# A change to a kernel

A Trainium2 kernel in raw Bass. Each change is traced through the code before it is run; then its result is given, and at the end why.

## The inputs

From the reference program:

~~~python
D_MODEL = 1024
BATCH = 1
SEQ = 1024
DEPTH = 1
DEC_BATCH = 1
DEC_SEQ = 32
PAST_LEN = 2048
CHUNK = 64
N_META = 16
Q_BLOCK = 128
EPS = 1e-6
NEG = -1e30
MLA_HEADS = 8
QK_NOPE = 64
QK_ROPE = 32
V_DIM = 64
Q_LORA = 256
KV_LORA = 128
ROPE_BASE = 10000.0
ATTN_SCALE = (QK_NOPE + QK_ROPE) ** -0.5
MLA_DIM = MLA_HEADS * V_DIM
MLA_COLS = Q_LORA + KV_LORA + QK_ROPE
RWKV_HEADS = 8
RWKV_HEAD = 64
RWKV_DIM = RWKV_HEADS * RWKV_HEAD
DECAY_LORA = 64
AAA_LORA = 64
GATE_LORA = 128
LNX_EPS = 64e-5
RWKV_COLS = 3 * RWKV_DIM + DECAY_LORA + AAA_LORA + GATE_LORA
IN_COLS = MLA_COLS + RWKV_COLS
MIX_DIM = MLA_DIM + RWKV_DIM
D_FF = -(-8 * D_MODEL // (3 * 256)) * 256
kernel_name = 'hymba_mla_rwkv7_streaming_step'
~~~

The reference program's inputs, by name, type and shape:

~~~text
x_prompt: float32 [1, 1024, 1024]
x_sample: float32 [1, 32, 1024]
cache_kv_latent: float32 [1, 2048, 128]
cache_k_rope: float32 [1, 2048, 32]
state_wkv: float32 [1, 8, 64, 64]
state_shift: float32 [1, 1792]
meta_tokens: float32 [16, 1024]
norm_mix_g: float32 [1024]
w_in: float32 [1024, 2208]
q_norm_g: float32 [256]
w_q_up: float32 [256, 768]
kv_norm_g: float32 [128]
w_kv_up: float32 [128, 1024]
qn_nope_g: float32 [64]
qn_rope_g: float32 [32]
kn_nope_g: float32 [64]
kn_rope_g: float32 [32]
attn_out_g: float32 [512]
mu_shift: float32 [1792]
w0: float32 [512]
w2: float32 [64, 512]
a0: float32 [512]
a2: float32 [64, 512]
g2: float32 [128, 512]
k_k: float32 [512]
k_a: float32 [512]
r_k: float32 [8, 64]
lnx_g: float32 [512]
lnx_b: float32 [512]
w_out: float32 [1024, 1024]
norm_ffn_g: float32 [1024]
w_gate: float32 [1024, 2816]
w_up: float32 [1024, 2816]
w_down: float32 [2816, 1024]
~~~

## The kernel

This version passes the check below. Parts that the changes do not touch are left out, as marked.

~~~python
import numpy as np
from contextlib import ExitStack
import concourse.bass as bass
from concourse import mybir
F32 = mybir.dt.float32
ALU = mybir.AluOpType
ACT = mybir.ActivationFunctionType
AX = mybir.AxisListType
P = 128
D = 1024
KD = D // P
SEQ, META, SAMPLE, PAST = 1024, 16, 32, 2048
CHUNK = 64
TILES = SEQ // P + 1
SAMPLE_ROW = CHUNK
H = 8
NOPE, ROPE, VD = 64, 32, 64
QKD = NOPE + ROPE
QL, KVL = 256, 128
MLA = QL + KVL + ROPE
RW = 512
# ... lines 22 to 28 left out
TOK = SEQ + SAMPLE
# ... lines 30 to 35 left out
DECAY = float(np.exp(np.float64(-0.5)))
ATTN_SCALE = float(QKD) ** -0.5
NEG = -1e30
LEVELS = (2, 4, 8, 16, 32)
VEC = {}
_at = 0
for _n, _w in (("q_norm_g", QL), ("kv_norm_g", KVL), ("kn_rope_g", ROPE), ("qn_nope_g", NOPE), ("qn_rope_g", ROPE),
               ("kn_nope_g", NOPE), ("mu_shift", RCOLS), ("w0", RW), ("a0", RW), ("k_k", RW), ("k_a", RW),
               ("r_k", RW), ("lnx_g", RW), ("lnx_b", RW)):
    VEC[_n] = (_at, _w)
    _at += _w
VECS = _at
CON = {}
_at = 0
for _n, _w in (("ident", P), ("one", 1), ("cum_inc", P), ("cum_exc", P), ("chunk", 2), ("b_mask", 2 * CHUNK),
               ("k_mask", 2 * CHUNK), ("eye", CHUNK), ("first", CHUNK), ("own", 2), ("levels", len(LEVELS) * CHUNK), ("live", 1),
               ("inv3", 3), ("inv24", 24), ("minus_half", 24), ("rope", TILES * 4 * ROPE // 2)):
# ... lines 53 to 55 left out
def constants():
    c = np.zeros((P, CONS), np.float32)
    def put(name, value):
        a, w = CON[name]
        c[:, a:a + w] = np.asarray(value, np.float32).reshape(P, w)
    row = np.arange(P)
    same = row[:, None] // CHUNK == row[None, :] // CHUNK
    put("ident", np.eye(P))
    put("one", np.ones((P, 1)))
    put("cum_inc", np.where(same & (row[:, None] <= row[None, :]), -DECAY, 0.0))
    put("cum_exc", np.where(same & (row[:, None] < row[None, :]), -DECAY, 0.0))
    put("chunk", np.where(row[:, None] // CHUNK == np.arange(2)[None, :], -DECAY, 0.0))
    i, t = (row % CHUNK)[:, None], np.arange(CHUNK)[None, :]
    pair = (i % 2 == 0) & (t == i + 1)
    put("b_mask", np.concatenate([pair, i <= t], 1))
    put("k_mask", np.concatenate([i < t, i <= t], 1))
    put("eye", i == t)
    put("own", row[:, None] // CHUNK == np.arange(2)[None, :])
    put("first", (i % 2 == 1) & (t == i - 1))
    put("levels", np.concatenate([(i // s % 2 == 1) & (t // s == i // s - 1) for s in LEVELS], 1))
    put("live", (row < META) | ((row >= SAMPLE_ROW) & (row < SAMPLE_ROW + SAMPLE)))
    put("inv3", np.broadcast_to([1 / QL, 1 / KVL, 1 / ROPE], (P, 3)))
    put("inv24", np.broadcast_to([1 / NOPE] * 16 + [1 / ROPE] * 8, (P, 24)))
    put("minus_half", np.full((P, 24), -0.5))
    half = ROPE // 2
    inv = np.float32(10000.0) ** (-np.arange(half, dtype=np.float32) / np.float32(half))
    pos = np.zeros((TILES, P), np.float32)
    pos[0, :META] = np.arange(META)
    pos[0, SAMPLE_ROW:SAMPLE_ROW + SAMPLE] = PAST + np.arange(SAMPLE)
    pos[1:] = (META + np.arange(SEQ)).reshape(TILES - 1, P)
    ang = pos.T[:, :, None] * inv[None, None, :]
    cos, sin = np.cos(ang), np.sin(ang)
    put("rope", np.concatenate([cos, cos, sin, -sin], 2).reshape(P, -1))
    return c
def bcast(ap, axis, n):
    shape = list(ap.shape)
    shape.insert(axis, n)
    return ap.unsqueeze(axis).broadcast_to(shape)
def layer_inputs(nc, g, io, phase):
# ... lines 95 to 103 left out
    wq = sb("wq", [P, QL // P, H * QKD])
    wkv = sb("wkv", [P, H * (NOPE + VD)])
    k_new = sb("k_new", [QKD, H, SAMPLE])
    q_new = sb("q_new", [QKD, H, SAMPLE])
    vec = sb("vec", [P, VECS])
# ... lines 109 to 116 left out
    krn = sb("krn", [P, 3, ROPE])
    kr = sb("kr", [P, ROPE])
# ... lines 119 to 123 left out
    g_cols = sb("g_cols", [P, 2])
    g_q = sb("g_q", [P, 1])
    tab_q = sb("tab_q", [P, 2, ROPE])
# ... lines 127 to 134 left out
    qts = area[0:QKD, 1536:2560].rearrange("p (h n) -> p h n", h=H)
    kts = area[0:QKD, 2816:3840].rearrange("p (h n) -> p h n", h=H)
# ... lines 137 to 169 left out
    SS_ = sb("state_s", [P, 4, CHUNK])
    both = psum[:, 512:1536].rearrange("p (a x) -> p a x", a=2)
# ... lines 172 to 174 left out
    CT, HQ, LAST = PAST // P, H * SAMPLE, TILES - 1
    def split(ap, *widths):
        at = [sum(widths[:i]) for i in range(len(widths) + 1)]
        return [ap[:, at[i]:at[i + 1]] for i in range(len(widths))]
    flat = lambda t: t[:, :, :].rearrange("p k n -> p (k n)")
    cT, krc, qa, r8 = split(flat(wsl[0]), CT * P, CT * ROPE, HQ, CT * 8)
    wT, krT, sqa, sqb, qr, ones = split(flat(wsl[1]), H * P, CT // 4 * P, RW, RW, HQ, P)
# ... lines 182 to 184 left out
    cT, krc, r8, wT = (x.rearrange("p (t n) -> p t n", n=n) for x, n in ((cT, P), (krc, ROPE), (r8, 8), (wT, P)))
    krT, cn = krT.rearrange("p (t n) -> p t n", n=P), cn.rearrange("p (t n) -> p t n", n=KVL + 1)
    sqs = [sqa, sqb]
    diag, pcs = (x.rearrange("p (f n) -> p f n", f=2) for x in (diag, pcs))
    sc = area[:, 0:CT * HQ].rearrange("p (t n) -> p t n", n=HQ)
    TOP, SPREAD, MIXED, TURNED, HEADS, OUT = range(1, 7)
    banks_a, banks_b, bank_c = [pb[0], pb[4]], [pb[6], pb[7]], pb[5]
    groups = [(a, min(a + 4, CT + 1)) for a in range(0, CT + 1, 4)]
    def score(a, b):
        return sc[:, a:b, :] if a < CT else sc_new.unsqueeze(1)
    def v_(name):
        a, w = VEC[name]
        return vec[:, a:a + w]
    def c_(name, rows=slice(0, P)):
        a, w = CON[name]
        return con[rows, a:a + w]
    v_rows = io.v.rearrange("t p h d -> (t p) h d")
    ident = c_("ident")
    heads = lambda ap: ap.rearrange("p (h n) -> p h n", h=H)
    eye8 = bcast(c_("eye"), 1, H)
    half = ROPE // 2
    n_lv = len(LEVELS)
    names = """x_in0 x_in1 con_in s_loaded x_squared xs_ok x_scaled ssq_ps mean_ok rstd_ok ip_ps p_ok sh_in
        lat_ssq st3_ms st3_ok lat_ok kr_ok latT_ps latT_ok xl_ok xk_ok xr_ok xv_ok lw_ok sg_e sg_ok loraT_ps loraT_ok lora_ps
        z_ok az_ok z_e a_e sig_ok a_ok up_ps sqk_ok sqq_ok v_ok kr96_ok gate_ok st24_ms st24_ok k96_ok q96_ok kT_ps qT_ps kts_ok qts_ok
        kkr_ok kksq_ok n8_ms n8_ok kk_ok kka_ok keff_ok rk_ok bon_ok cum_ps rR_e kK_e eA_ok kA_ok pc_ok R_ok A_ok B_ok K_ok
        XT_ps XT_act XT_dve G1_ps G2_ps Lraw_ok E_ok D_ok GBm_ok GKm_ok Ls_ok T1_ps T1_ok ED_ps GKV_ps GKV_ok AT_ps AT_ok W_ps W_ok
        SA_ps SA_ok dS_ps S_ok Y_ps bonv_ok yc_ok ysq_ok v8_ms v8_ok gate_ps rw_ok rwT_ps rwT_ok
        st_lat st_kv st_rw st_end init_ok w_sl0 w_sl1 w_sl2 dve_run act_run pool_run dve_once act_once pool_once
        cache_in cnew_in wT_ps wT_ok qn_ps qa_ok qr_ok krT_ps krT_ok kn_ps sq_ok red_ok ms_ok r_ok s_ps
        s1_ok sc_ok ct_ps ct_ok new_ok fill mx_ok end_ps top_ok diag_ok sub_ok e_ok inv_ok pcn_ok pct_ok
        asq_ok am_ok ar_ok as_ok at_ok""".split()
    s = {n: sem(n) for n in names}
    def tab(t):
        a = CON["rope"][0] + t * 2 * ROPE
        return con[:, a:a + 2 * ROPE]
    class Run:
        def __init__(self, engine, name):
            self.e, self.sem, self.n = engine, s[name], 0
        def __call__(self, ins):
            self.n += 1
            ins.then_inc(self.sem, 1)
            self.e.wait_ge(self.sem, self.n)
    def shifted(t):
        return 112 + 48 * t
    block = phase.block()
    @block.sync
    def _(sp):
        sp.dma_start(xt[0][:, :, :], io.x_tiles[0]).then_inc(s["x_in0"], 16)
        sp.dma_start(gmix[:, :], io.g_mix).then_inc(s["con_in"], 16)
        sp.dma_start(con[:, :], io.con).then_inc(s["con_in"], 16)
        for n in range(SLOTS):
            sp.dma_start(wsl[n][:, :, :], io.w_in[n]).then_inc(s[f"w_sl{n}"], 16)
# ... lines 238 to 245 stand in the diff
        def shift(f):
            b = f % 2
            pr, sh = proj[b][:, MLA:], mixed[b]
            sp.wait_ge(s["p_ok"], f * IPC + IPC)
            if f == 0:
                sp.wait_ge(s["init_ok"], 1)
                sp.dma_start(proj[b][P - 1:P, MLA:], proj[b][META - 1:META, MLA:]).then_inc(s["sh_in"], 16)
                for a in (0, CHUNK):
                    sp.dma_start(sh[a + 16:a + CHUNK, :], pr[a + 15:a + CHUNK - 1, :]).then_inc(s["sh_in"], 16)
                    sp.dma_start(sh[a + 1:a + 16, :], pr[a:a + 15, :]).then_inc(s["sh_in"], 16)
                sp.dma_start(sh[CHUNK:CHUNK + 1, :], io.state_shift).then_inc(s["sh_in"], 16)
                sp.dma_start(io.shift_s, pr[SAMPLE_ROW + SAMPLE - 1:SAMPLE_ROW + SAMPLE, :]).then_inc(s["sh_in"], 16)
                return
            if f >= 2:
                sp.wait_ge(s["Y_ps"], f - 1)
                sp.wait_ge(s["bonv_ok"], f - 1)
            sp.wait_ge(s["sh_in"], shifted(f - 1))
            sp.dma_start(sh[16:, :], pr[15:P - 1, :]).then_inc(s["sh_in"], 16)
            sp.dma_start(sh[1:16, :], pr[0:15, :]).then_inc(s["sh_in"], 16)
            sp.dma_start(sh[0:1, :], proj[1 - b][P - 1:P, MLA:]).then_inc(s["sh_in"], 16)
        def sample_loads():
            sp.dma_start(krc, io.cache_kr.rearrange("a n d -> n a d")).then_inc(s["cache_in"], 16)
            for i in range(4):
                sp.dma_start(cT[:, 4 * i:4 * i + 4, :], io.cache_c[4 * i:4 * i + 4].rearrange("a c n -> c a n")
                             ).then_inc(s["cache_in"], 16)
            sp.dma_start(g_at, io.g_attn).then_inc(s["cache_in"], 16)
            sp.wait_ge(s["fill"], 3)
            sp.wait_ge(s["st_lat"], 64)
            sp.dma_start(cn[0:SAMPLE, CT, 0:KVL], io.c_s).then_inc(s["cnew_in"], 16)
        def step(t):
            f = t + 1
            if f < TILES:
                shift(f)
                if f == LAST:
                    sample_loads()
                if f + 2 < TILES:
                    sp.wait_ge(s["ip_ps"], f * IPC + IPC)
                    sp.dma_start(xt[f % 2][:, :, :], io.x_tiles[f + 2]).then_inc(s[f"x_in{f % 2}"], 16)
            if t >= 1:
                store_rw(t - 1)
            if f < TILES:
                sp.wait_ge(s["kr_ok"], f + 1)
                if f == 0:
                    sp.dma_start(io.c_p[0:META, :], lat[0:META, QL:]).then_inc(s["st_lat"], 16)
                    sp.dma_start(io.kr_p[0:META, :], kr[0:META, :]).then_inc(s["st_lat"], 16)
                    sp.dma_start(io.c_s, lat[SAMPLE_ROW:SAMPLE_ROW + SAMPLE, QL:]).then_inc(s["st_lat"], 16)
                    sp.dma_start(io.kr_s, kr[SAMPLE_ROW:SAMPLE_ROW + SAMPLE, :]).then_inc(s["st_lat"], 16)
                else:
                    a = f * P + META - P
                    sp.dma_start(io.c_p[a:a + P, :], lat[:, QL:]).then_inc(s["st_lat"], 16)
                    sp.dma_start(io.kr_p[a:a + P, :], kr[:, :]).then_inc(s["st_lat"], 16)
# ... lines 297 to 312 left out
        for out, S in ((io.wkv_s, SS_), (io.wkv_p, SP_)):
# ... lines 314 to 322 left out
    def _(pe):
# ... lines 324 to 408 left out
        def transposes_k(f):
# ... lines 410 to 414 left out
            for h in range(H):
                last = pe.transpose(pb[4 + h // 4][0:QKD, h % 4 * P:(h % 4 + 1) * P], k96[:, h, :], ident)
            last.then_inc(s["kT_ps"], 1)
        def transposes_q(f):
# ... lines 419 to 421 left out
            for h in range(H):
                last = pe.transpose(pb[6 + h // 4][0:QKD, h % 4 * P:(h % 4 + 1) * P], q96[:, h, :], ident)
# ... lines 424 to 434 left out
        def transposes_x(f):
# ... lines 436 to 438 left out
            for kind, (buf, ok) in enumerate(((aA[f % 2], "A_ok"), (rR, "R_ok"), (aB[f % 2], "B_ok"), (kK[f % 2], "K_ok"))):
# ... lines 440 to 517 left out
        def state_in(t, c):
            S = SS_ if t == 0 and c == 1 else SP_
# ... lines 520 to 525 left out
            else:
                pe.wait_ge(s["init_ok"], 1)
# ... lines 528 to 535 left out
        def state_close(t, c):
            S = SS_ if t == 0 and c == 1 else SP_
# ... lines 538 to 562 left out
        def sample_setup(t, i):
# ... lines 564 to 580 left out
            else:
                pe.wait_ge(s["krT_ok"], 1)
                for h in range(H):
                    w = slice(h * SAMPLE, (h + 1) * SAMPLE)
                    mm(pb[0][:, w], wT[0:NOPE, h, :], q_new[0:NOPE, h, :])
# ... lines 586 to 589 left out
        def sample_keys(t, k):
# ... lines 591 to 600 left out
                pe.wait_ge(s["sq_ok"], k - 1)
            mm(A[:, :], cT[:, k, :], wkv[:, :].rearrange("p (h n) -> p h n", h=H)[:, :, 0:NOPE]).then_inc(s["kn_ps"], 1)
            if k < 2:
                pe.wait_ge(s["D_ok"], LAST * n_lv + 1)
            else:
                pe.wait_ge(s["sc_ok"], k - 1)
            mm(B[:, 0:HQ], cT[:, k, :], qa)
            r = slice(32 * (k % 4), 32 * (k % 4) + 32)
            mm(B[:, HQ:], krT[r, k // 4, :], qr[r, :]).then_inc(s["s_ps"], 1)
            if k % 4 == 3:
                i = k // 4
                if i:
                    pe.wait_ge(s["ct_ok"], i)
                else:
                    pe.wait_ge(s["rwT_ok"], LAST)
                for x in range(4):
                    last = pe.transpose(bank_c[:, x * P:(x + 1) * P], cT[:, 4 * i + x, :], ident)
                last.then_inc(s["ct_ps"], 1)
        def sample_top():
            pe.wait_ge(s["ct_ok"], CT // 4)
            pe.wait_ge(s["mx_ok"], CT + 1)
            for f in range(2):
                last = pe.transpose(bank_c[:, f * P:(f + 1) * P], mx[:, f * P:(f + 1) * P], ident)
            last.then_inc(s["end_ps"], 1)
            pe.wait_ge(s["diag_ok"], 2)
            for f in range(2):
                last = mm(banks_b[0][:, f * P:(f + 1) * P], ones, diag[:, f, :])
            last.then_inc(s["end_ps"], 1)
        def sample_mix():
            pe.wait_ge(s["sq_ok"], CT)
            pe.wait_ge(s["cnew_in"], 16)
            for i, (a, b) in enumerate(groups):
                pe.wait_ge(s["e_ok"], i + 1)
                for k in range(a, b):
                    for f in range(2):
                        last = mm(banks_a[f][:, 0:KVL + 1], score(k, k + 1)[:, 0, f * P:(f + 1) * P], cn[:, k, :], k == 0, k == CT)
            last.then_inc(s["end_ps"], 1)
        def sample_heads():
            pe.wait_ge(s["pcn_ok"], 2)
            for f in range(2):
                last = pe.transpose(bank_c[:, f * P:(f + 1) * P], pcs[:, f, :], ident)
            last.then_inc(s["end_ps"], 1)
            pe.wait_ge(s["pct_ok"], 1)
            for h in range(H):
                last = mm(banks_b[0][0:SAMPLE, h * VD:(h + 1) * VD], pcT[:, h * SAMPLE:(h + 1) * SAMPLE],
                          wkv[:, h * P + NOPE:(h + 1) * P])
            last.then_inc(s["end_ps"], 1)
            pe.wait_ge(s["as_ok"], 1)
            for j in range(4):
                last = pe.transpose(banks_b[1][:, j * SAMPLE:(j + 1) * SAMPLE], at_s[:, j * P:(j + 1) * P], ident[0:SAMPLE, 0:SAMPLE])
            last.then_inc(s["end_ps"], 1)
        pe.wait_ge(s["con_in"], 32)
# ... lines 653 to 659 stand in the diff
        transposes_lat(0)
        F(4)
        transposes_lora(0)
        F(2)
        lora(0)
        F(2)
        up(0)
        F(4)
        F(2)
        transposes_k(0)
        F(2)
        transposes_q(0)
        ssq(2, F)
        F(2)
        cum(0)
        F(2)
        transposes_x(0)
        F(2)
        scores_b(0)
        F.rest()
        scores_k(0)
        for t in range(TILES):
            f = t + 1
            F = Fill(t + 2)
            level_t(t, 0)
            F(2)
            sample_setup(t, 0)
            sample_keys(t, 0)
            level_ed(t, 0)
            sample_keys(t, 1)
            F(2)
            transposes_lat(f)
            level_t(t, 1)
            if t:
                transposes_rw(t - 1)
            F(2)
            sample_setup(t, 1)
            sample_keys(t, 2)
            level_ed(t, 1)
            F(1)
            transposes_lora(f)
            sample_keys(t, 3)
            level_t(t, 2)
            lora(f)
            F(1)
            sample_keys(t, 4)
            level_ed(t, 2)
            up(f)
            sample_setup(t, 2)
            sample_keys(t, 5)
            level_t(t, 3)
            F(2)
# ... lines 712 to 755 left out
    def _(act):
# ... lines 757 to 774 left out
        def squares_lat(f):
# ... lines 776 to 783 left out
            act.activation(junk[:, 0:ROPE], pr[:, QL + KVL:MLA], ACT.Square, accum_out=st3[:, 2:3]).then_inc(s["lat_ssq"], 1)
# ... lines 785 to 795 left out
            if f >= TILES:
                return
            xm = mixed[f % 2]
            act.wait_ge(s["xl_ok"], f + 1)
            run(act.activation(lw[:, 0:LORA], xm[:, 3 * RW:3 * RW + LORA], ACT.Tanh))
            copy(lw[:, LORA:P], xm[:, 3 * RW + LORA:3 * RW + P]).then_inc(s["lw_ok"], 1)
            act.activation(sg, xm[:, 3 * RW + P:], ACT.Tanh, scale=0.5).then_inc(s["sg_e"], 1)
        def lora_out(f):
            if f >= TILES:
                return
            act.wait_ge(s["loraT_ps"], f + 1)
            copy(loraT[f % 2][:, :], pb[6][:, 0:2 * P]).then_inc(s["loraT_ok"], 1)
        def sigmoids(f):
            if f >= TILES:
                return
            act.wait_ge(s["z_ok"], f + 1)
            act.activation(sig[:, :], sig[:, :], ACT.Tanh, scale=0.5).then_inc(s["z_e"], 1)
            act.wait_ge(s["az_ok"], f + 1)
            act.activation(av[:, :], av[:, :], ACT.Tanh, scale=0.5).then_inc(s["a_e"], 1)
        def key_squares(f):
            if f >= TILES:
                return
            act.wait_ge(s["kkr_ok"], f + 1)
            act.activation(tmp[:, :], kk[:, :], ACT.Square).then_inc(s["kksq_ok"], 1)
        def growth(f):
            if f >= TILES:
                return
            act.wait_ge(s["sig_ok"], f + 1)
            act.activation(aA[f % 2][:, :], sig[:, :], ACT.Exp, scale=DECAY).then_inc(s["eA_ok"], 1)
        def up_out(f):
            if f >= TILES:
                return
            act.wait_ge(s["up_ps"], f + 1)
            kv = [four(pb[4 + i][:, :]) for i in range(2)]
            qp = [four(pb[6 + i][:, 0:384]) for i in range(2)]
            run(act.activation(sqk[:, 0:4, :], kv[0][:, :, 0:NOPE], ACT.Square))
            act.activation(sqk[:, 4:8, :], kv[1][:, :, 0:NOPE], ACT.Square).then_inc(s["sqk_ok"], 1)
            run(act.activation(sqq[:, 0:4, :], qp[0], ACT.Square))
            act.activation(sqq[:, 4:8, :], qp[1], ACT.Square).then_inc(s["sqq_ok"], 1)
            run(copy(vst[:, 0:4, :], kv[0][:, :, NOPE:]))
            copy(vst[:, 4:8, :], kv[1][:, :, NOPE:]).then_inc(s["v_ok"], 1)
            act.wait_ge(s["kr_ok"], f + 1)
            copy(k96[:, :, NOPE:], bcast(kr[:, :], 1, H)).then_inc(s["kr96_ok"], 1)
        def keys_out(f):
            if f >= TILES:
                return
            act.wait_ge(s["kT_ps"], f + 1)
            run(copy(kts[:, 0:4, :], four(pb[4][0:QKD, :])))
            copy(kts[:, 4:8, :], four(pb[5][0:QKD, :])).then_inc(s["kts_ok"], 1)
        def queries_out(f):
            if f >= TILES:
                return
# ... lines 848 to 853 stand in the diff
                last.then_inc(s["act_once"], 1)
                act.wait_ge(s["act_once"], 1)
                copy(k_new[:, :, :], kts[:, :, SAMPLE_ROW:SAMPLE_ROW + SAMPLE]).then_inc(s["act_once"], 1)
                last = copy(q_new[:, :, :], qts[:, :, SAMPLE_ROW:SAMPLE_ROW + SAMPLE])
            last.then_inc(s["qts_ok"], 1)
        def decays(f):
            if f >= TILES:
                return
            act.wait_ge(s["cum_ps"], f + 1)
            act.activation(kK[f % 2][:, :], pb[4][:, :], ACT.Exp, scale=-1.0).then_inc(s["kK_e"], 1)
            act.activation(rR[:, :], pb[4][:, :], ACT.Exp).then_inc(s["rR_e"], 1)
            act.activation(pc[f % 2][:, :], pb[6][:, 0:8], ACT.Exp).then_inc(s["pc_ok"], 1)
        def x_out(f):
            if f >= TILES:
                return
            act.wait_ge(s["XT_ps"], f + 1)
            run(copy(XT[:, 0], pb[4][:, :].rearrange("p (a n) -> p a n", a=4)))
            copy(XT[:, 1], pb[5][:, :].rearrange("p (a n) -> p a n", a=4)).then_inc(s["XT_act"], 1)
        def l_out(f):
            if f >= TILES:
                return
            act.wait_ge(s["G1_ps"], f + 1)
            run(copy(Lraw[:, 0::2, :], four(pb[6][:, 0:256])))
            copy(Lraw[:, 1::2, :], four(pb[7][:, 0:256])).then_inc(s["Lraw_ok"], 1)
        def e_out(t, i):
            act.wait_ge(s["ED_ps"], t * n_lv + i + 1)
            copy(by_pair(Em), y_ps).then_inc(s["E_ok"], 1)
        def values_out(t):
            act.wait_ge(s["GKV_ps"], t + 1)
            act.wait_ge(s["ED_ps"], t * n_lv + n_lv)
            copy(GKV[:, :, :], heads(pb[3][:, :])).then_inc(s["GKV_ok"], 1)
        def absorbed(t):
            act.wait_ge(s["AT_ps"], t + 1)
            copy(AT, psum[:, 512:1536].rearrange("p (c x) -> p c x", c=2)[:, :, 0:256].rearrange("p c (j n) -> p c j n", j=4)).then_inc(s["AT_ok"], 1)
        def y_square(t):
            act.wait_ge(s["yc_ok"], t + 1)
            if t:
                act.wait_ge(s["rw_ok"], t)
            act.activation(ysq[:, :], yb[:, :], ACT.Square).then_inc(s["ysq_ok"], 1)
        def gate_out(t):
            act.wait_ge(s["gate_ps"], t + 1)
            act.wait_ge(s["v8_ms"], t + 1)
            copy(ysq[:, :], pb[3][:, :]).then_inc(s["gate_ok"], 1)
        def sample_setup(t, i):
            if t != LAST - 1:
                return
            if i < 2:
                act.wait_ge(s["wT_ps"], i + 1)
                copy(wT[:, 4 * i:4 * i + 4, :], four(pb[0][:, :])).then_inc(s["wT_ok"], 1)
            else:
                act.wait_ge(s["krT_ps"], 1)
                copy(krT, pb[0][:, :].rearrange("p (i n) -> p i n", i=CT // 4)).then_inc(s["krT_ok"], 1)
                for r in (slice(0, 32), slice(64, 96)):
                    copy(qr[r, :], q_new[NOPE:, :, :].rearrange("p h n -> p (h n)")).then_inc(s["qr_ok"], 1)
# ... lines 908 to 920 left out
        def sample_weights():
            for i, (a, b) in enumerate(groups):
# ... lines 923 to 1001 left out
    def _(pool):
        run = Run(pool, "pool_run")
        tt = pool.tensor_tensor
# ... lines 1005 to 1047 left out
        def keys(f):
            if f >= TILES:
                return
            pool.wait_ge(s["xk_ok"], f + 1)
            tt(kk[:, :], mixed[f % 2][:, k_cols], v_("k_k"), ALU.mult).then_inc(s["kkr_ok"], 1)
        def key_norms(f):
            if f >= TILES:
                return
            rsqrt(n8[:, :], n8[:, :], "n8_ok", "n8_ms", f, 8)
        def qk_norms(f):
            if f >= TILES:
                return
            rsqrt(st24[:, :], st24[:, :], "st24_ok", "st24_ms", f, 24)
        def lat_norms(f):
            if f >= TILES:
                return
            rsqrt(st3[:, :], st3[:, :], "st3_ok", "st3_ms", f, 3)
        def products(f):
            if f >= TILES:
                return
            xm = mixed[f % 2]
            pool.wait_ge(s["a_ok"], f + 1)
            pool.wait_ge(s["kk_ok"], f + 1)
            pool.wait_ge(s["keff_ok"], f + 1)
            tt(av[:, :], av[:, :], kk[:, :], ALU.mult).then_inc(s["kka_ok"], 1)
            pool.wait_ge(s["xr_ok"], f + 1)
            run(tt(tmp[:, :], xm[:, r_cols], v_("r_k"), ALU.mult))
            tt(tmp[:, :], tmp[:, :], keff[:, :], ALU.mult).then_inc(s["rk_ok"], 1)
        def receptance(f):
            if f >= TILES:
                return
            pool.wait_ge(s["A_ok"], f + 1)
            tt(rR[:, :], rR[:, :], mixed[f % 2][:, r_cols], ALU.mult).then_inc(s["R_ok"], 1)
        def bonus(t):
            pool.wait_ge(s["bon_ok"], t + 1)
            if t:
                pool.wait_ge(s["rw_ok"], t)
            run(tt(heads(bv[:, :]), heads(mixed[t % 2][:, v_cols]), bcast(b8[t % 2][:, :], 2, CHUNK), ALU.mult))
            tt(bv[:, :], bv[:, :], v_("lnx_b"), ALU.add).then_inc(s["bonv_ok"], 1)
        def sample_fill(t):
            if t != LAST - 1:
                return
            pool.wait_ge(s["ip_ps"], TILES * IPC)
            pool.memset(cn[:, CT, :], 0.0).then_inc(s["fill"], 1)
            pool.memset(ones, 1.0).then_inc(s["fill"], 1)
            pool.wait_ge(s["fill"], 2)
            pool.memset(cn[:, :, KVL:], 1.0).then_inc(s["fill"], 1)
        def sample_norms(t, first, n):
            if t != LAST:
                return
            for k in range(first, first + n):
                pool.wait_ge(s["ms_ok"], k + 1)
                tt(r8[:, k, :], r8[:, k, :], c_("minus_half")[:, 0:8], ALU.pow).then_inc(s["r_ok"], 1)
# ... lines 1101 to 1112 stand in the diff
        keys(0)
        key_norms(0)
        mixes_v(0)
        qk_norms(0)
        products(0)
        pool.wait_ge(s["p_ok"], IPC)
        square_x(2)
        row_factor(2)
        receptance(0)
        level_mask(0, 0)
        level_mask(0, 1)
        for t in range(TILES):
            f = t + 1
            sample_fill(t)
            lat_norms(f)
            level_mask(t, 2)
            sample_norms(t, 0, 2)
            mixes_r(f)
            level_mask(t, 3)
            sample_norms(t, 2, 2)
            keys(f)
            mixes_v(f)
            level_mask(t, 4)
            key_norms(f)
            qk_norms(f)
            products(f)
            square_x(t + 3)
            bonus(t)
            sample_norms(t, 4, 12)
            receptance(f)
            row_factor(t + 3)
            level_mask(f, 0)
            level_mask(f, 1)
            rsqrt(v8[:, :], v8[:, :], "v8_ok", "v8_ms", t, 8)
        pool.wait_ge(s["am_ok"], 1)
        tt(norm[0:SAMPLE, :], norm[0:SAMPLE, :], c_("minus_half")[0:SAMPLE, 0:1], ALU.pow).then_inc(s["ar_ok"], 1)
    @block.vector
    def _(dve):
        run = Run(dve, "dve_run")
        tt, ts, stt = dve.tensor_tensor, dve.tensor_scalar, dve.scalar_tensor_tensor
        red = lambda out, in_: dve.tensor_reduce(out, in_, AX.X, ALU.add)
        four = lambda bank: bank.rearrange("p (h n) -> p h n", h=4)
        def named(ins, name, value):
            ins.then_inc(s[name], 1)
            dve.wait_ge(s[name], value)
        def x_sum(p):
            if p >= TILES:
                return
            dve.wait_ge(s["x_squared"], p + 1)
            if p:
                dve.wait_ge(s["ssq_ps"], p)
            red(xs[:, :], xsq[:, :, :].rearrange("p k n -> p n k")).then_inc(s["xs_ok"], 1)
# ... lines 1165 to 1186 left out
        def rope_key(f):
# ... lines 1188 to 1192 left out
            run(tt(krn[:, 1, :], krn[:, 0, :], tb[:, 0:ROPE], ALU.mult))
            run(tt(krn[:, 2, :], krn[:, 0, :], tb[:, ROPE:], ALU.mult))
# ... lines 1195 to 1226 left out
        def rates(f):
# ... lines 1228 to 1231 left out
            if f == 0:
                last.then_inc(s["dve_once"], 1)
                dve.wait_ge(s["dve_once"], 2)
# ... lines 1235 to 1238 left out
        def qk_sums(f):
# ... lines 1240 to 1244 left out
            run(red(st24[:, 8:16], sqq[:, :, 0:NOPE]))
            run(red(st24[:, 16:24], sqq[:, :, NOPE:]))
# ... lines 1247 to 1258 left out
        def keys(f):
# ... lines 1260 to 1264 left out
            run(tt(k96[:, 0:4, 0:NOPE], kv[0][:, :, 0:NOPE], bcast(st24[:, 0:4], 2, NOPE), ALU.mult))
            named(tt(k96[:, 4:8, 0:NOPE], kv[1][:, :, 0:NOPE], bcast(st24[:, 4:8], 2, NOPE), ALU.mult), "k96_ok", f + 1)
        def queries(f):
# ... lines 1268 to 1270 left out
            for i in range(2):
                run(tt(q96[:, 4 * i:4 * i + 4, 0:NOPE], qp[i][:, :, 0:NOPE], bcast(st24[:, 8 + 4 * i:12 + 4 * i], 2, NOPE), ALU.mult))
                run(tt(q96[:, 4 * i:4 * i + 4, NOPE:], qp[i][:, :, NOPE:], bcast(st24[:, 16 + 4 * i:20 + 4 * i], 2, ROPE), ALU.mult))
            rot = q96[:, :, NOPE:]
# ... lines 1275 to 1284 left out
        def decayed_bk(f):
# ... lines 1286 to 1289 left out
            if f == 0:
                ts(kK[b][:, :], kK[b][:, :], c_("live"), None, ALU.mult).then_inc(s["dve_once"], 1)
                dve.wait_ge(s["dve_once"], 3)
# ... lines 1293 to 1341 left out
        def state_out(t, c):
            S = SS_ if t == 0 and c == 1 else SP_
# ... lines 1344 to 1368 left out
        def sample_setup(t):
            if t != LAST - 1:
                return
            dve.wait_ge(s["ip_ps"], TILES * IPC)
            for r in (slice(32, 64), slice(96, 128)):
                dve.tensor_copy(qr[r, :], q_new[NOPE:, :, :].rearrange("p h n -> p (h n)")).then_inc(s["qr_ok"], 1)
            named(dve.memset(sc_new, NEG), "new_ok", 1)
            dve.wait_ge(s["qn_ps"], 1)
            dve.tensor_copy(qa, pb[0][:, 0:HQ]).then_inc(s["qa_ok"], 1)
            named(dve.tensor_copy(sc_new[0:SAMPLE, :], pb[0][0:SAMPLE, HQ:]), "new_ok", 2)
            named(dve.tensor_copy(mx, sc_new), "mx_ok", 1)
        def sample_scores(t, k):
            if t != LAST:
                return
            if k < CT:
                if k == 0:
                    dve.wait_ge(s["st_kv"], kv_stored(TILES))
                dve.wait_ge(s["sq_ok"], k + 1)
                named(red(r8[:, k, :], heads(sqs[k % 2])), "red_ok", k + 1)
                ts(r8[:, k, :], r8[:, k, :], 1.0 / NOPE, EPS, ALU.mult, ALU.add).then_inc(s["ms_ok"], 1)
            if k:
                k, B = k - 1, banks_b[(k - 1) % 2]
                dve.wait_ge(s["s_ps"], k + 1)
                dve.wait_ge(s["r_ok"], k + 1)
                named(tt(heads(sc[:, k, :]), heads(B[:, 0:HQ]), bcast(r8[:, k, :], 2, SAMPLE), ALU.mult), "s1_ok", k + 1)
                named(tt(sc[:, k, :], sc[:, k, :], B[:, HQ:], ALU.add), "sc_ok", k + 1)
                named(tt(mx, mx, sc[:, k, :], ALU.max), "mx_ok", k + 2)
        def sample_top():
            dve.wait_ge(s["end_ps"], TOP)
            named(dve.tensor_reduce(top, bank_c[:, 0:2 * P].rearrange("p (f n) -> p f n", f=2), AX.X, ALU.max), "top_ok", 1)
            for f in range(2):
                ts(diag[:, f, :], ident, top[:, f:f + 1], None, ALU.mult).then_inc(s["diag_ok"], 1)
        def sample_weights():
            dve.wait_ge(s["end_ps"], SPREAD)
            for a, b in groups:
                tt(score(a, b), score(a, b), bcast(banks_b[0][:, 0:HQ], 1, b - a), ALU.subtract).then_inc(s["sub_ok"], 1)
        def sample_heads():
            dve.wait_ge(s["end_ps"], MIXED)
            for f in range(2):
                dve.reciprocal(inv[:, f:f + 1], banks_a[f][:, KVL:KVL + 1]).then_inc(s["inv_ok"], 1)
            dve.wait_ge(s["inv_ok"], 2)
            for f in range(2):
                ts(pcs[:, f, :], banks_a[f][:, 0:KVL], inv[:, f:f + 1], None, ALU.mult).then_inc(s["pcn_ok"], 1)
            dve.wait_ge(s["end_ps"], TURNED)
            dve.tensor_copy(pcT, bank_c[:, 0:HQ]).then_inc(s["pct_ok"], 1)
            dve.wait_ge(s["asq_ok"], 1)
            ts(norm[0:SAMPLE, :], norm[0:SAMPLE, :], 1.0 / MLA_OUT, EPS, ALU.mult, ALU.add).then_inc(s["am_ok"], 1)
            dve.wait_ge(s["ar_ok"], 1)
            ts(at_s, banks_b[0][0:SAMPLE, :], norm[0:SAMPLE, 0:1], None, ALU.mult).then_inc(s["as_ok"], 1)
            dve.wait_ge(s["end_ps"], OUT)
            dve.wait_ge(s["cache_in"], 96)
            tt(g.mix_s[:, :, :], banks_b[1][:, 0:P].rearrange("p (j n) -> p j n", j=4), bcast(g_at, 2, SAMPLE), ALU.mult
               ).then_inc(s["at_ok"], 1)
# ... lines 1422 to 1429 stand in the diff
        lats(0)
        rope_key(0)
        mix_lora(0)
        mix_key(0)
        lora_add(0)
        key_norm(0)
        rates(0)
        qk_sums(0)
        key_mods(0)
        keys(0)
        queries(0)
        x_sum(2)
        row_mean(2)
        decayed_a(0)
        decayed_bk(0)
        bonus_sum(0)
        x_out(0)
        masks_b(0)
        masks_k(0)
        for t in range(TILES):
            f = t + 1
            level_t(t, 0)
            sample_scores(t, 0)
            lat_means(f)
            if t:
                y_out(t - 1)
            lats(f)
            level_d(t, 0)
            sample_scores(t, 1)
            rope_key(f)
            level_t(t, 1)
            sample_scores(t, 2)
            mix_lora(f)
            level_d(t, 1)
            sample_scores(t, 3)
            mix_key(f)
            level_t(t, 2)
            sample_scores(t, 4)
            lora_add(f)
            level_d(t, 2)
            sample_scores(t, 5)
            key_norm(f)
            rates(f)
            level_t(t, 3)
            sample_scores(t, 6)
            qk_sums(f)
            level_d(t, 3)
            sample_scores(t, 7)
            key_mods(f)
            level_t(t, 4)
            sample_scores(t, 8)
            keys(f)
# ... lines 1482 to 1510 left out
def prompt_attention(nc, g, io, phase):
# ... lines 1512 to 1518 left out
    at = [sum(SEQ - q for q in first[:k]) for k in range(TILES + 1)]
# ... lines 1520 to 1529 left out
    ones = sb("ones", [P, P])
    g_attn = sb("g_attn", [P, 4])
    ident = con[:, CON["ident"][0]:CON["ident"][0] + P]
    one = con[:, CON["one"][0]:CON["one"][0] + 1]
# ... lines 1534 to 1539 left out
    through = [max(u for u, (kt, _, _) in enumerate(units_b) if kt <= k) + 1 for k in range(TILES)]
# ... lines 1541 to 1571 left out
    def _(sp):
        def load_qk(head):
            b = head % 4
            sp.dma_start(qT[b][0:QKD, :], io.qT[:, head, :]).then_inc(s[f"qk_in{b}"], 16)
            sp.dma_start(kT[b][0:QKD, :], io.kT[:, head, :]).then_inc(s[f"qk_in{b}"], 16)
# ... lines 1577 to 1599 left out
    def _(pe):
        def maxima(head):
            b = head % 4
            pe.wait_ge(s[f"qk_in{b}"], head // 4 * 32 + 32)
            for u, (t, _, x, y, _) in enumerate(units_a):
# ... lines 1605 to 1609 left out
                pe.matmul(bank(pos)[:, 0:y - x], qT[b][0:QKD, t * P:(t + 1) * P], kT[b][0:QKD, x:y], start=True, stop=True
# ... lines 1611 to 1620 left out
        def weights(head):
            b = head % 4
            pe.wait_ge(s["r_ok"], head * NR + NR)
            for u, (k, x, y) in enumerate(units_b):
# ... lines 1625 to 1645 left out
        def sums(pair):
            pe.wait_ge(s["ones_ok"], 1)
            pe.wait_ge(s["tot_ok"], 2 * pair + 2)
            for half in range(2):
                pe.wait_ge(s["raw_ok"], 2 * pair + half + 1)
                for a in range(2):
                    last = pe.matmul(pb[6 + half][64 * a:64 * a + 64, :], ones[:, 0:64], tot[a][:, half * HALF:half * HALF + HALF],
# ... lines 1653 to 1676 left out
        for t in range(QT_N):
            pe.wait_ge(s["diag_ok"], t + 1)
            last = pe.matmul(pb[6 + t // 4][:, t % 4 * P:(t % 4 + 1) * P], ones[:, :], diag[:, t, :], start=True, stop=True)
# ... lines 1680 to 1682 left out
    def _(act):
        def rows(head):
            for u in range(NR):
                act.wait_ge(s["r_ps"], head * NR + u + 1)
                act.activation(qT[head % 4][QKD:QKD + 1, u * 512:(u + 1) * 512], bank(pos_r(head, u))[0:1, :], ACT.Copy
                               ).then_inc(s["r_ok"], 1)
        def weights(head):
            p = pT[head % 2]
            for u, (k, x, y) in enumerate(units_b):
# ... lines 1692 to 1694 left out
                if x == first[k]:
                    steps = [80] if k == 0 else [16, 80] if k < QT_N else [16]
                    parts = [(x + CHUNK * i, x + CHUNK * i + CHUNK, n) for i, n in enumerate(steps)]
# ... lines 1698 to 1729 left out
    def _(pool):
# ... lines 1731 to 1763 left out
        for b in range(4):
            fix(qT[b][QKD:P, :], 0.0)
            fix(kT[b][QKD:P, :], 0.0)
            fix(kT[b][QKD:QKD + 1, :], 1.0)
# ... lines 1768 to 1770 left out
        pool.memset(ones[:, :], 1.0).then_inc(s["ones_ok"], 1)
# ... lines 1772 to 1781 left out
    def _(dve):
        def maxima(head):
            for u, (t, slot, x, y, end) in enumerate(units_a):
# ... lines 1785 to 1822 left out
def tail(nc, g, io, phase):
# ... lines 1824 to 1840 left out
    ones = hid_[:, 6 * TOK:6 * TOK + P]
# ... lines 1842 to 1872 left out
    def _(sp):
# ... lines 1874 to 1896 left out
        for n, (nh, j) in enumerate(DOWN):
# ... lines 1898 to 1938 left out
    def _(pe):
# ... lines 1940 to 1949 left out
        def row_sums():
            pe.wait_ge(s["acc_ok"], KD)
            for t, w in enumerate(width):
                last = pe.matmul(pb[6][0:w, t:t + 1], acc[:, t * P:t * P + w], ones[:, 0:1], start=True, stop=True)
            last.then_inc(s["ssq_ps"], 1)
        def row_factors():
            pe.wait_ge(s["diag_ok"], TT_)
            for t, w in enumerate(width):
                last = pe.matmul(pb[4 + t // 4][:, t % 4 * P:t % 4 * P + w], ones[0:w, :], diag[0:w, t, 0:w], start=True, stop=True)
# ... lines 1959 to 2010 left out
        for n, (nh, j) in enumerate(DOWN):
# ... lines 2012 to 2085 left out
        tt = pool.tensor_tensor
# ... lines 2087 to 2120 left out
    def _(dve):
        tt, stt = dve.tensor_tensor, dve.scalar_tensor_tensor
# ... lines 2123 to 2126 left out
        dve.memset(ones, 1.0).then_inc(s["zero"], 1)
# ... lines 2128 to 2208 left out
        for n, (nh, j) in enumerate(DOWN):
# ... lines 2210 to 2258 left out
    def __exit__(self, *a):
        return self.ctx.__exit__(*a)
    def sb(self, name, shape):
        return self.ctx.enter_context(self.nc.sbuf_tensor(name, shape, F32))
    def block(self):
        return self.ctx.enter_context(self.nc.Block())
class Shared:
    pass
def nc_bank_run(g, first, n):
    return g.psum[:, 512 * first:512 * (first + n)]
def hybrid_layer(nc, io):
    with ExitStack() as ctx:
        g = Shared()
        taken = []
        def take(name):
            taken.append(nc.alloc_semaphore(name=name))
            return taken[-1]
        g.sem = take
        psum = ctx.enter_context(nc.psum_tensor("psum", [P, 8 * 512], F32))
        g.psum = psum
        g.pb = [psum[:, 512 * i:512 * (i + 1)] for i in range(8)]
        g.con = ctx.enter_context(nc.sbuf_tensor("con", [P, CONS], F32))
        with Phase(nc) as early:
            g.mix_s = early.sb("mix_s", [P, 4, SAMPLE])
            with Phase(nc) as phase:
                layer_inputs(nc, g, io, phase)
            nc.clear_and_free_semaphores(taken)
            nc.all_engine_barrier()
            g.mixT = early.sb("mixT", [P, KD, TOK])
            for part in (prompt_attention, tail):
                with Phase(nc) as phase:
                    part(nc, g, io, phase)
def kernel(**inputs):
    import concourse.bacc as _bacc
    from concourse.bass_utils import run_bass_kernel_spmd as _run
    a = {n: np.asarray(v) for n, v in inputs.items()}
    T = np.ascontiguousarray
    rows = np.zeros((TILES * P, D), np.float32)
    rows[0:META] = a["meta_tokens"]
    rows[SAMPLE_ROW:SAMPLE_ROW + SAMPLE] = a["x_sample"][0]
    rows[P:] = a["x_prompt"][0]
    pairs = np.zeros((P, 4, P), np.float32)
    for h in range(H):
        r = slice(CHUNK * (h % 2), CHUNK * (h % 2) + CHUNK)
        pairs[r, h // 2, r] = a["state_wkv"][0, h].T
    ext = {
        "x_tiles": T(rows.reshape(TILES, P, KD, P).transpose(0, 3, 2, 1)),
        "x_cols": T(np.concatenate([a["x_prompt"][0], a["x_sample"][0]]).T.reshape(KD, P, TOK)),
        "w_in": T(a["w_in"].reshape(KD, P, IPC, IPW).transpose(2, 1, 0, 3)),
        "g_mix": T(a["norm_mix_g"].reshape(KD, P).T),
        "con": constants(),
        "vec": np.concatenate([a[n].reshape(-1) for n in VEC]),
# ... lines 2311 to 2317 stand in the diff
        "cache_c": T(a["cache_kv_latent"][0].reshape(PAST // P, P, KVL).transpose(0, 2, 1)),
        "cache_kr": a["cache_k_rope"][0].reshape(PAST // P, P, ROPE),
        "g_attn": T(a["attn_out_g"].reshape(4, P).T),
        "g_ffn": T(a["norm_ffn_g"].reshape(KD, P).T),
        "w_out": T(a["w_out"].reshape(KD, P, KD, P).transpose(2, 1, 0, 3)),
        "w_gate": T(a["w_gate"].reshape(KD, P, FB, P).transpose(2, 1, 0, 3)),
        "w_up": T(a["w_up"].reshape(KD, P, FB, P).transpose(2, 1, 0, 3)),
        "w_down": T(a["w_down"].reshape(FB, P, KD, P).transpose(2, 1, 0, 3)),
    }
    outs = {
        "y": (KD, P, TOK), "c_p": (KEYS, KVL), "kr_p": (KEYS, ROPE), "wkv_p": (P, 4, CHUNK), "shift_p": (1, RCOLS),
        "c_s": (SAMPLE, KVL), "kr_s": (SAMPLE, ROPE), "wkv_s": (P, 4, CHUNK), "shift_s": (1, RCOLS),
    }
    scratch = {"kT": (H, QKD, KEYS), "qT": (H, QKD, SEQ), "v": (TILES, P, H, VD), "rwT": (4, P, TILES * P)}
    nc = _bacc.Bacc("TRN2", target_bir_lowering=False, num_devices=1)
    io = Shared()
    arrays = {}
    io.x_tiles = None
    handles = {}
    for n, v in ext.items():
        arrays["in_" + n] = v
        handles[n] = nc.dram_tensor("in_" + n, v.shape, F32, kind="ExternalInput").ap()
    for n, v in outs.items():
        handles[n] = nc.dram_tensor("out_" + n, v, F32, kind="ExternalOutput").ap()
    for n, v in scratch.items():
        handles[n] = nc.dram_tensor("scratch_" + n, v, F32, kind="Internal").ap()
    handles["kT"] = handles["kT"].rearrange("h d n -> d h n")
    handles["qT"] = handles["qT"].rearrange("h d n -> d h n")
    handles["rwT"] = handles["rwT"].rearrange("j p n -> p j n")
    vars(io).update(handles)
    hybrid_layer(nc, io)
    r = _run(nc, [arrays], core_ids=[0]).results[0]
    def state(x):
        return T(x.reshape(2, CHUNK, 4, CHUNK).transpose(2, 0, 3, 1).reshape(1, H, CHUNK, CHUNK))
    y = r["out_y"].reshape(D, TOK).T
    return (T(y[None, :SEQ]), T(y[None, SEQ:]), r["out_c_p"][None], r["out_kr_p"][None], state(r["out_wkv_p"]),
            r["out_shift_p"], r["out_c_s"][None], r["out_kr_s"][None], state(r["out_wkv_s"]), r["out_shift_s"])
~~~

## The check

Each version is built for the chip and then run in the instruction-level simulator with its race detector on. The run must end, and the outputs must be finite and agree with the reference within bounds. A version can fail by a data race, a semaphore race, a deadlock, NaN or inf, wrong values, a read of memory that it has not written, or a refusal by the build. The simulator fills memory that was never written with NaN and refuses most reads of bytes that still belong to an earlier tile.

## Change 1, to the kernel above

~~~diff
--- before.py
+++ after.py
@@ -238,8 +238,11 @@
         sp.dma_start(xt[1][:, :, :], io.x_tiles[1]).then_inc(s["x_in1"], 16)
         for dst, src in ((vec[:, :], io.vec.partition_broadcast(P)), (w2a2[:, :], io.w2a2), (wq[:, :, :], io.w_q_up),
                          (wkv[:, :], io.w_kv_up), (g2[:, :], io.g2), (SS_[0:64], io.state_wkv[0:64, :, 0:64]),
-                         (SS_[64:], io.state_wkv[64:, :, 64:]), (g_cols[0:QKD, :], io.g_cols)):
+                         (SS_[64:], io.state_wkv[64:, :, 64:])):
             sp.dma_start(dst, src).then_inc(s["s_loaded"], 16)
+        for i, name in enumerate(("qn_nope_g", "kn_nope_g")):
+            a = VEC[name][0]
+            sp.dma_start(g_cols[0:NOPE, i:i + 1], io.vec[a:a + NOPE].rearrange("(d o) -> d o", o=1)).then_inc(s["s_loaded"], 16)
         def store_rw(t):
             sp.wait_ge(s["rwT_ok"], t + 1)
             sp.dma_start(io.rwT[:, :, t * P:(t + 1) * P], rwT[:, :, :]).then_inc(s["st_rw"], 16)
@@ -653,7 +656,7 @@
         F = Fill(0)
         ssq(0, F)
         F.rest()
-        pe.wait_ge(s["s_loaded"], 16 * 8)
+        pe.wait_ge(s["s_loaded"], 16 * 9)
         F = Fill(1)
         pe.wait_ge(s["p_ok"], IPC)
         ssq(1, F)
@@ -848,6 +851,7 @@
             act.wait_ge(s["qT_ps"], f + 1)
             if f == 0:
                 act.wait_ge(s["dve_once"], 1)
+                act.wait_ge(s["init_ok"], 1)
             run(copy(qts[:, 0:4, :], four(pb[6][0:QKD, :]), scale=g_q[0:QKD, 0:1]))
             last = copy(qts[:, 4:8, :], four(pb[7][0:QKD, :]), scale=g_q[0:QKD, 0:1])
             if f == 0:
@@ -1101,12 +1105,14 @@
         pool.memset(SP_[:, :, :], 0.0).then_inc(s["pool_once"], 1)
         pool.memset(mixed[0][0:1, :], 0.0).then_inc(s["pool_once"], 1)
         pool.wait_ge(s["pool_once"], 2)
+        pool.memset(g_q[NOPE:QKD, :], 1.0).then_inc(s["pool_once"], 1)
+        pool.wait_ge(s["pool_once"], 3)
         pool.sem_inc(s["init_ok"], 1)
         pool.wait_ge(s["con_in"], 32)
         square_x(0)
         row_factor(0)
         square_x(1)
-        pool.wait_ge(s["s_loaded"], 16 * 8)
+        pool.wait_ge(s["s_loaded"], 16 * 9)
         row_factor(1)
         lat_norms(0)
         mixes_r(0)
@@ -1422,8 +1428,8 @@
         x_sum(0)
         row_mean(0)
         x_sum(1)
-        dve.wait_ge(s["s_loaded"], 16 * 8)
-        tt(g_q[0:QKD, :], g_cols[0:QKD, 0:1], g_cols[0:QKD, 1:2], ALU.mult).then_inc(s["dve_once"], 1)
+        dve.wait_ge(s["s_loaded"], 16 * 9)
+        tt(g_q[0:NOPE, :], g_cols[0:NOPE, 0:1], g_cols[0:NOPE, 1:2], ALU.mult).then_inc(s["dve_once"], 1)
         dve.wait_ge(s["dve_once"], 1)
         row_mean(1)
         lat_means(0)
@@ -2311,7 +2317,6 @@
         "w_q_up": T(a["w_q_up"].reshape(QL // P, P, H * QKD).transpose(1, 0, 2)),
         "w_kv_up": a["w_kv_up"],
         "w2a2": np.concatenate([a["w2"], a["a2"]]),
-        "g_cols": T(np.stack([np.concatenate([a[n].reshape(-1), np.ones(ROPE, np.float32)]) for n in ("qn_nope_g", "kn_nope_g")], axis=1)),
         "g2": a["g2"],
         "state_wkv": pairs,
         "state_shift": a["state_shift"],
~~~

### Trace

1. The diff, hunk by hunk.
- Hunk 1 (sync): drops the DMA `(g_cols[0:QKD, :], io.g_cols)` from the `s_loaded` loop. Adds two DMAs from `io.vec` into `g_cols[0:NOPE, i:i + 1]`, each `.then_inc(s["s_loaded"], 16)`.
- Hunk 2 (PE): the wait on `s_loaded` goes from `16 * 8` to `16 * 9`.
- Hunk 3 (ACT, `queries_out`, f == 0): adds `act.wait_ge(s["init_ok"], 1)` before the copies that read `g_q[0:QKD, 0:1]`.
- Hunk 4 (Pool): adds `memset(g_q[NOPE:QKD, :], 1.0)` with an increment of `pool_once` and a wait for 3, both before `sem_inc(init_ok)`. The `s_loaded` wait becomes `16 * 9`.
- Hunk 5 (DVE): the `s_loaded` wait becomes `16 * 9`. The product into `g_q` shrinks from partitions 0:96 to 0:64.
- Hunk 6 (host): removes the input `g_cols`.

2. Count of `s_loaded`. The old tuple has vec, w2a2, wq, wkv, g2, `SS_[0:64]`, `SS_[64:]` and g_cols: 8 DMAs, 128, which agrees with the old `16 * 8`. The new tuple has 7, and the added loop has 2: 9 DMAs, 144 = `16 * 9`. Can a wait be met by a partial set? The Trainium skill, "DMA: Bandwidth & Descriptors", warns that several DMAs in flight on one semaphore can fill an intermediate count, and that only the full increment means the data landed. The waits on PE, Pool and DVE all ask for 144, the total of every printed increment, so they pass only once all nine have landed. The ACT start-up code and the other phases are left out; the printed ACT lines hold no wait on `s_loaded`, and no other is assumed.

3. Source indices of the new DMAs. VEC offsets run: q_norm_g 0 (256), kv_norm_g 256 (128), kn_rope_g 384 (32), qn_nope_g 416 (64), qn_rope_g 480 (32), kn_nope_g 512 (64). Trip i = 0 reads `io.vec[416:480]` into `g_cols[0:64, 0:1]`. Trip i = 1 reads `io.vec[512:576]` into `g_cols[0:64, 1:2]`. The host builds `"vec"` as `np.concatenate([a[n].reshape(-1) for n in VEC])`, the same order as the offsets. Those are the arrays that the removed `np.stack` put in rows 0:64 of columns 0 and 1, so the loaded values are unchanged.

4. Legality of the new DMAs. The source is 1-D DRAM, fp32, rearranged by `"(d o) -> d o", o=1` to [64, 1]. The destination `g_cols` is `[P, 2]` fp32 in SBUF, sliced to [64, 1]. Shapes and dtypes agree, so no cast is involved and the sync queue can carry it. The partition comes from dim 0 alone. Is the last dim strided? It holds one element on both sides, so each of the 64 partitions gets one 4-byte run, far below 65,535 descriptors per engine. The two DMAs write bytes 0–3 and bytes 4–7 of each row, and no element is named twice. Whether a 4-byte write disturbs the neighbouring 4 bytes while the other DMA is in flight, the Trainium skill does not say. As access patterns the two are disjoint, so they leave no common byte to order. `io.vec` is also read by the broadcast DMA, which is read against read.

5. Bytes of `g_cols` that lost their writer. Rows 64:96 were the ones padding and are now never written. Does anything still read them? The only printed reader is `tt(g_q[0:NOPE, :], g_cols[0:NOPE, 0:1], g_cols[0:NOPE, 1:2], ALU.mult)`, which covers rows 0:64. It sits behind `dve.wait_ge(s["s_loaded"], 16 * 9)`. Both SBUF inputs start at partition 0, in one quadrant. The name `io.g_cols` appeared only in the removed tuple entry, so the removed host key leaves no printed dangling use.

6. Writers of `g_q` before its first read. ACT reads `scale=g_q[0:QKD, 0:1]`, partitions 0:96. Partitions 0:64 come from the DVE product. Partitions 64:96 come from `pool.memset(g_q[NOPE:QKD, :], 1.0)`. The old value there was 1.0 × 1.0 = 1.0, so the memset reproduces it. The two writers cover disjoint partitions and need no order between them. The memset targets SBUF, which Pool can write, and covers 32 partitions from 64, a whole quadrant. All 96 partitions have a writer.

7. Ordering the memset against the ACT read. The Trainium skill, "PSUM — Partial Sum Buffer", states that an increment on a sequencer-only instruction is no completion signal, so `pool.sem_inc(s["init_ok"], 1)` needs a wait in front of it. The neighbours on Pool run as follows: the `SP_` memset and the `mixed[0][0:1]` memset each add 1, the wait for 2 passes, the new memset adds 1 on completion, and `pool.wait_ge(s["pool_once"], 3)` holds the queue until then. Only after that does `init_ok` become 1. Could the value 3 be met by another increment? The third increment is issued after the wait for 2, and it is the only one outstanding among the printed lines. ACT then has `act.wait_ge(s["init_ok"], 1)` ahead of both scaled copies at f = 0. For f = 1, a middle tile such as 4, and the last tile 8, the waits are skipped, but they stand earlier in ACT's own stream and `g_q` has no later printed writer. The chain memset → `pool_once` 3 → `init_ok` 1 → ACT copy is complete.

8. The DVE half keeps its chain. The product increments `dve_once` to 1, DVE waits for 1, and ACT has `act.wait_ge(s["dve_once"], 1)`. The later values 2 in `rates` and 3 in `decayed_bk` are unchanged, since the number of increments is the same.

9. Other users of the touched semaphores. `init_ok` is still incremented once, and its waiters in `shift(0)` and `state_in` still ask for 1; it arrives one memset later. `pool_once` now ends at 3 instead of 2. No other printed line waits on it or increments it; Pool lines 1005 to 1047 are left out.

10. Deadlock. The new memset and `sem_inc` depend only on Pool's own earlier memsets, ahead of `pool.wait_ge(s["con_in"], 32)`, so the new ACT wait is always met. The two new DMAs are issued on sync in the opening run, before `shift` or `step` performs any wait, so 144 is reached without help from another engine. No cycle forms. No allocation grows, so no space sum is needed.

11. Weighing. Every count agrees: 9 DMAs against 144, three Pool increments against the wait for 3. Values in `g_q` equal the old ones on all 96 partitions, and the unwritten rows of `g_cols` have no printed reader. The riskiest new access is ACT's read of `g_q[64:96]`, now written by Pool. It is closed by `act.wait_ge(s["init_ok"], 1)` together with `pool.wait_ge(s["pool_once"], 3)`. Next in risk are the single-column DMAs, whose shapes, dtype and bounds check out in steps 3 and 4. The forecast is that this version builds, runs to the end and passes the check.

Verdict before the run: it passes the check (chance of passing: 88 in 100).

### Result

The version passed the check. It also gave the right result on a Trainium2 chip.

## Why change 1 passed

A near version failed with a data race:

~~~text
RaceCondition: Serialization hazard (Pool instruction with Q7 core 4 writing SBUF partitions 64-79 then Pool instruction with Q7 core 0 writing SBUF partitions 64-79): the earlier instruction is Pool instruction #5 and engine Pool is only synchronized with Pool instructions through #4 when the current instruction issues; two Q7 cores both reading, or both writing, the same 16 SBUF partitions at the same time can corrupt data and hang the Pool engine (seen on trn2 hardware). Make the Pool engine wait for the earlier instruction's completion before it issues the current one.
Earlier instruction:
[cut]
~~~

From that version to this one:

~~~diff
--- before.py
+++ after.py
@@ -1105,4 +1105,5 @@
         pool.memset(SP_[:, :, :], 0.0).then_inc(s["pool_once"], 1)
         pool.memset(mixed[0][0:1, :], 0.0).then_inc(s["pool_once"], 1)
+        pool.wait_ge(s["pool_once"], 2)
         pool.memset(g_q[NOPE:QKD, :], 1.0).then_inc(s["pool_once"], 1)
         pool.wait_ge(s["pool_once"], 3)
~~~

The weakest place is the new `pool.memset(g_q[NOPE:QKD, :], 1.0)`, which writes partitions 64 to 95. It is safe because it follows `pool.wait_ge(s["pool_once"], 2)`, a line the passing kernel already had, so both earlier memsets have completed.

The near version lacks that wait. Its message names Q7 core 4 and then core 0 writing partitions 64-79. The earlier instruction is cut. It is likely `pool.memset(SP_[:, :, :], 0.0)`, whose shape is left out, and the later one is likely the `g_q` memset; `mixed[0][0:1, :]` touches partition 0 only. The tensors differ, so no byte is shared.

The deciding rule comes from the message: two Q7 cores must not both write, or both read, the same 16 partitions at once. The Trainium skill, "GPSIMD Engine Reference", says consecutive Pool instructions are no barrier between cores, but warns only of stale reads.

The wait for 3 separates the memset from later Pool work and, through `init_ok`, orders the ACT read. The near version on a chip: not run.

The trace in hindsight. The forecast was right, but the trace missed the risk that the near version exposes. The counts hold: 7 + 2 = 9 DMAs, 144; offsets 416 and 512.

Step 7 came closest. It noted that "the wait for 2 passes" before the memset, but used it only for counting; the value 3 needs all three increments with or without that wait. Step 6 checked the memset's memory and quadrant, not overlap between Q7 cores. Step 11 named the ACT read as riskiest instead.

Steps 2, 5 and 9 rested on left-out lines; the pass shows no stale wait or reader was caught there. Step 4's doubt about neighbouring 4-byte writes did not show in the chip result.

To carry over. When a change adds a Pool instruction that starts at a partition other than 0, check that Pool waits for completion of neighbouring Pool instructions covering the same partitions, before and after it, even where the tensors differ.
